# A change to a kernel

A Trainium2 kernel in Tile. Each change is traced through the code before it is run; then its result is given, and at the end why.

## The inputs

From the reference program:

~~~python
D_MODEL = 1024
BATCH = 1
SEQ = 512
DEPTH = 1
PLE_DIM = 256
D_MIX = D_MODEL
CONV_WIDTH = D_MIX // 2
CONV_HEADS = 8
POOL_WIDTH = D_MIX - CONV_WIDTH
POOL_WINDOWS = (2, 4, 8, 16)
POOL_GROUP = POOL_WIDTH // len(POOL_WINDOWS)
IN_PROJ_WIDTH = 3 * CONV_WIDTH + POOL_WIDTH
CONV_K = 3
PEER_HEADS = 8
PEER_QDIM = 256
PEER_HALF = PEER_QDIM // 2
N_KEYS = 128
N_EXPERTS = N_KEYS * N_KEYS
PEER_TOPK = 16
TOKEN_BLOCK = 128
EPS = 1e-6
kernel_name = "hybrid_conv_pool_peer_block"
_drawn_inputs = setup_inputs
def setup_inputs(seed: int = 0) -> dict:
    key = jax.random.key(seed)
    ks = jax.random.split(key, 20)
    f32 = jnp.float32
    def nrm(k, shape, scale):
        return jax.random.normal(k, shape, f32) * scale
    def gain(k, shape):
        return 1.0 + 0.05 * jax.random.normal(k, shape, f32)
    return {
        "x": nrm(ks[0], (BATCH, SEQ, D_MODEL), 1.0),
        "p": nrm(ks[1], (DEPTH, BATCH, SEQ, PLE_DIM), 1.0),
        "g_mix": gain(ks[2], (DEPTH, D_MODEL)),
        "w_in": nrm(ks[3], (DEPTH, D_MODEL, IN_PROJ_WIDTH), D_MODEL ** -0.5),
        "conv_w": nrm(ks[4], (DEPTH, CONV_K, CONV_WIDTH), CONV_K ** -0.5),
        "pool_w": nrm(ks[5], (DEPTH, len(POOL_WINDOWS), POOL_GROUP, POOL_GROUP), POOL_GROUP ** -0.5),
        "pool_scale": gain(ks[6], (DEPTH, POOL_WIDTH)),
        "w_o": nrm(ks[7], (DEPTH, D_MIX, D_MODEL), D_MIX ** -0.5),
        "g_ffn": gain(ks[8], (DEPTH, D_MODEL)),
        "w_q": nrm(ks[9], (DEPTH, D_MODEL, PEER_HEADS * PEER_QDIM), D_MODEL ** -0.5),
        "sub_keys": nrm(ks[10], (DEPTH, PEER_HEADS, 2, N_KEYS, PEER_HALF), PEER_HALF ** -0.5),
        "expert_u": nrm(ks[11], (DEPTH, N_EXPERTS, D_MODEL), D_MODEL ** -0.5),
        "expert_v": nrm(ks[12], (DEPTH, N_EXPERTS, D_MODEL), PEER_HEADS ** -0.5),
        "g_ple": gain(ks[13], (DEPTH, D_MODEL)),
        "w_ple_gate": nrm(ks[14], (DEPTH, D_MODEL, D_MODEL), D_MODEL ** -0.5),
        "w_ple_proj": nrm(ks[15], (DEPTH, PLE_DIM, D_MODEL), PLE_DIM ** -0.5),
        "g_final": gain(ks[16], (D_MODEL,)),
    }
def setup_inputs(seed=0):
    import zlib
    import numpy as np
    out = dict(_drawn_inputs(seed))
    spreads = {}
    factors = {'g_ple': 7.703}
    for name, (base, spread) in spreads.items():
        noise = np.random.default_rng([zlib.crc32(name.encode()), seed]).standard_normal(out[name].shape)
        drawn = base * np.exp(spread * noise) if base else spread * noise
        out[name] = __import__('jax').numpy.asarray(drawn.astype(out[name].dtype))
    for name, factor in factors.items():
        out[name] = (out[name] * factor).astype(out[name].dtype)
    return out
~~~

## The kernel

This version passes the check below.

~~~python
from contextlib import ExitStack
import concourse.bass as bass
import concourse.tile as tile
from concourse import mybir
from concourse._compat import with_exitstack
F32 = mybir.dt.float32
F32R = mybir.dt.float32r
F16 = mybir.dt.float16
I32 = mybir.dt.int32
U32 = mybir.dt.uint32
AF = mybir.ActivationFunctionType
OP = mybir.AluOpType
AX = mybir.AxisListType
P = 128
T = 512
NT = T // P
D = 1024
DC = D // P
H = 8
K = 16
NE = 128
ND = 3
TD = ND * P
TG = 32
NTG = TD // TG
OB = 8
EPS = 1e-6
GS = 2.0 ** 14
LOW = -3.0e38
WINDOWS = (2, 4, 8, 16)
PAD = 8
NB = 76
NR = 8
NG = 24
PRE = 2
SLACK = 3
AHEAD_G = 2
G_END = 6
LAG = 2
GB = 3
AHEAD = 600
LEAD = 3
OHB = 2
GGB = 2
URB = 2
G_START = 10
G_RATE1 = 0.7
RATES = (1.5, 3.3, 2.8)
MAIN_ORDER = ((ND, 0, 99), (0, 0, 99), (1, 0, 99), (2, 0, 99))
SEGS = [(0, 1, 16), (1, 1, 8), (2, 1, 5), (3, 1, 4), (4, 1, 3), (5, 3, 2), (8, 8, 1)]
NCAND = sum(n * b for _, n, b in SEGS)
@with_exitstack
def block_kernel(ctx: ExitStack, tc: tile.TileContext, x, pT_in, g_cols, w_in, conv_w, pool_w,
                 pool_scale, w_o, g_ffn, w_q, keysT, u_rows, u_blk, v_rows, g_ple, w_gate, w_proj,
                 g_final, inv_cnt, iota_rep, iota_c, ident_in, out):
    nc = tc.nc
    PS = bass.MemoryType.PSUM
    consts = ctx.enter_context(tc.tile_pool(name="consts", bufs=1))
    dram = ctx.enter_context(tc.tile_pool(name="dram", bufs=1, space=bass.MemoryType.DRAM))
    small = ctx.enter_context(tc.tile_pool(name="small", bufs=2))
    sbx = ExitStack()
    xpool = sbx.enter_context(tc.tile_pool(name="xt", bufs=1))
    sh = ExitStack()
    hpool = sh.enter_context(tc.tile_pool(name="h", bufs=1, side="right"))
    A_d = dram.tile([NE // 4, P, 4 * TD], F32, name="A_d")
    G_d = dram.tile([(NE - NG) // 4, P, NTG, 4 * TG], F32, name="G_d")
    ple_d = dram.tile([NT, P, D], F32, name="ple_d")
    h_d = dram.tile([NT, P, D], F32, name="h_d")
    h = hpool.tile([P, NT, D], F32, name="h")
    def const(name, ap, shape, dt=F32):
        c = consts.tile(shape, dt, name=name)
        nc.sync.dma_start(c, ap)
        return c
    def bcast(ap):
        return bass.AP(tensor=ap.tensor, offset=ap.offset, ap=[[0, P], [1, D]])
    iotar = consts.tile([P, 2, P, OB], F16, name="iotar")
    act = consts.tile([P, P], F32, name="act")
    eidx = consts.tile([P, P], I32, name="eidx")
    gate3 = consts.tile([P, P], F32, name="gate3")
    xrow = consts.tile([P, D], F32, name="xrow")
    def split_ld(src, hi, lo):
        nc.scalar.activation(hi, src, AF.Copy)
        nc.vector.tensor_tensor(lo, src, hi.bitcast(F32), op=OP.subtract)
    def rstd(src, scratch, parts=None):
        ss = small.tile([P, 1], F32, name="ss")
        if parts is None:
            nc.scalar.activation(scratch, src, AF.Square, accum_out=ss)
        else:
            nc.vector.tensor_tensor(ss, parts[:, 0:1], parts[:, 1:2], op=OP.add)
        ms = small.tile([P, 1], F32, name="ms")
        nc.vector.tensor_scalar(ms, ss, 1.0 / D, EPS, op0=OP.mult, op1=OP.add)
        sq = small.tile([P, 1], F32, name="sq")
        nc.scalar.activation(sq, ms, AF.Sqrt)
        r = small.tile([P, 1], F32, name="r")
        nc.vector.reciprocal(r, sq)
        t = small.tile([P, 1], F32, name="nt")
        nc.vector.tensor_tensor(t, r, r, op=OP.mult)
        nc.vector.tensor_tensor(t, t, ms, op=OP.mult)
        nc.vector.tensor_scalar(t, t, -0.5, 1.5, op0=OP.mult, op1=OP.add)
        r2 = small.tile([P, 1], F32, name="r2", bufs=4)
        nc.vector.tensor_tensor(r2, r, t, op=OP.mult)
        return r2
    def mm3(ps, lh, ll, rh, rl, start, stop):
        nc.tensor.matmul(ps, lh, rh, start=start, stop=False)
        nc.tensor.matmul(ps, lh, rl, start=False, stop=False)
        nc.tensor.matmul(ps, ll, rh, start=False, stop=stop)
    ss_ = ExitStack()
    psx = ExitStack()
    psum = psx.enter_context(tc.tile_pool(name="psA", bufs=1, space=PS))
    def xT_chunk(gi, rows, hi, lo, c):
        ps = psum.tile([P, T], F32, name="tp" if c % 2 else "g", bufs=2)
        for t in range(NT):
            nc.tensor.transpose(ps[:, t * P:(t + 1) * P], rows[t][:, c * P:(c + 1) * P], ident)
        g = gcol[:, gi, c:c + 1]
        nc.scalar.activation(hi[:, c], ps, AF.Copy, scale=g)
        nc.vector.scalar_tensor_tensor(lo[:, c], ps, g, hi[:, c].bitcast(F32), op0=OP.mult, op1=OP.subtract)
    def xT_tiles():
        return (xpool.tile([P, DC, T], F32R, name="xH"), xpool.tile([P, DC, T], F32R, name="xL"))
    st = ExitStack()
    wpool = st.enter_context(tc.tile_pool(name="w", bufs=2, side="right"))
    xsp = st.enter_context(tc.tile_pool(name="xsp", bufs=4, side="right"))
    sm = ExitStack()
    mpool = sm.enter_context(tc.tile_pool(name="mix", bufs=1, side="right"))
    wk = sm.enter_context(tc.tile_pool(name="wk", bufs=2, side="right"))
    def norm_rows(t):
        sc = xsp.tile([P, D], F32, name="xs")
        r = rstd(h[:, t], sc)
        nc.vector.tensor_scalar(sc, h[:, t], r, None, op0=OP.mult)
        return sc
    def piece_dma(w, c0):
        raw = wpool.tile([P, DC, 256], F32, name="wraw")
        nc.sync.dma_start(raw, w[:, c0:c0 + 256].rearrange("(c p) n -> p c n", p=P))
        return raw
    def piece_hl():
        return (wpool.tile([P, DC, 256], F32R, name="wH"), wpool.tile([P, DC, 256], F32R, name="wL"))
    def piece(w, c0):
        raw = piece_dma(w, c0)
        hl = piece_hl()
        split_ld(raw, *hl)
        return hl
    def projT(w, xh, xl, b):
        ps = psum.tile([P, T], F32, name="acc", bufs=4)
        for c in range(DC):
            s = slice(b * P, (b + 1) * P)
            mm3(ps, w[0][:, c, s], w[1][:, c, s], xh[:, c], xl[:, c], c == 0, c == DC - 1)
        return ps
    pT = wk.tile([P, 2, T], F32, name="pT", bufs=1)
    nc.sync.dma_start(pT, pT_in.rearrange("(c p) n -> p c n", p=P))
    wp = {}
    def ple_w(hf):
        wp[hf] = wk.tile([P, 2, 512], F32, name="wp", bufs=2)
        nc.sync.dma_start(wp[hf], w_proj[:, hf * 512:(hf + 1) * 512].rearrange("(c p) n -> p c n", p=P))
    def ple(t, hf):
        o = wk.tile([P, 512], F32, name="pleo", bufs=4)
        ps = psum.tile([P, T], F32, name="acc", bufs=4)
        for c in range(2):
            nc.tensor.matmul(ps, pT[:, c, t * P:(t + 1) * P], wp[hf][:, c], start=c == 0, stop=c == 1)
        nc.scalar.activation(o, ps, AF.Copy)
        nc.sync.dma_start(ple_d[t][:, hf * 512:(hf + 1) * 512], o)
    order = [6, 7, 2, 4, 0, 3, 5, 1]
    pieces = {}
    start = ExitStack()
    start.enter_context(tc.manual_schedule())
    warm = small.tile([P, 1], F32, name="warm")
    nc.vector.memset(warm, 1.0)
    nc.scalar.activation(warm, warm, AF.Sqrt)
    ple_w(0)
    nc.sync.dma_start(h[:, 0], x[:P])
    ident = const("ident", ident_in, [P, P])
    gcol = const("gcol", g_cols, [P, 2, DC])
    for t in range(1, NT):
        nc.sync.dma_start(h[:, t], x[t * P:(t + 1) * P])
    raw0 = piece_dma(w_in, order[0] * 256)
    raw1 = piece_dma(w_in, order[1] * 256)
    xs = []
    for t in range(NT):
        xs.append(norm_rows(t))
        if t:
            ple(t - 1, 0)
    ple(NT - 1, 0)
    cw = const("cw", conv_w, [P, 4, 3])
    psc = const("psc", pool_scale, [P, 4])
    pw = wk.tile([P, 4, P], F32, name="pw", bufs=1)
    nc.sync.dma_start(pw, pool_w.rearrange("g c d -> c g d"))
    inv = wk.tile([P, 4, T], F32, name="inv", bufs=1)
    nc.sync.dma_start(inv, bass.AP(tensor=inv_cnt.tensor, offset=inv_cnt.offset, ap=[[0, P], [T, 4], [1, T]]))
    w0, w1 = piece_hl(), piece_hl()
    pieces[order[0]], pieces[order[1]] = w0, w1
    xh, xl = xT_tiles()
    first = [psum.tile([P, T], F32, name="acc", bufs=4) for _ in range(2)]
    for c in range(DC + LEAD):
        if c < DC:
            split_ld(raw0[:, c], w0[0][:, c], w0[1][:, c])
            xT_chunk(0, xs, xh, xl, c)
        d = c - LEAD
        if d >= 0:
            split_ld(raw1[:, d], w1[0][:, d], w1[1][:, d])
            for b in range(2):
                s = slice(b * P, (b + 1) * P)
                mm3(first[b], w0[0][:, d, s], w0[1][:, d, s], xh[:, d], xl[:, d], d == 0, d == DC - 1)
    start.close()
    steps = const("steps", bass.AP(tensor=iota_c.tensor, offset=iota_c.offset,
                                   ap=[[0, P], [K * H, 3], [H, K], [1, H]]), [P, 3, K, H], F16)
    ple_w(1)
    nc.sync.dma_start(iotar.rearrange("p a b c -> p (a b c)"), bass.AP(tensor=iota_rep.tensor, offset=iota_rep.offset,
                                     ap=[[0, P], [1, 2 * P * OB]]))
    mixH = mpool.tile([P, DC, T], F32R, name="mixH")
    mixL = mpool.tile([P, DC, T], F32R, name="mixL")
    def pool_group(g, ps):
        n = PAD + T + PAD
        u = wk.tile([P, n], F32, name="pu", bufs=1)
        nc.vector.memset(u[:, :PAD], 0.0)
        nc.vector.memset(u[:, PAD + T:], 0.0)
        nc.scalar.activation(u[:, PAD:PAD + T], ps, AF.Copy)
        sa = wk.tile([P, n], F32, name="psa", bufs=1)
        sb = wk.tile([P, n], F32, name="psb", bufs=1)
        nc.vector.tensor_tensor(sa[:, 1:n], u[:, 0:n - 1], u[:, 1:n], op=OP.add)
        cur, oth, lo, hi = sa, sb, 1, n
        d = 1
        for _ in range(g):
            nlo, nhi = lo + d, hi - d
            nc.vector.tensor_tensor(oth[:, nlo:nhi], cur[:, nlo - d:nhi - d], cur[:, nlo + d:nhi + d], op=OP.add)
            cur, oth, lo, hi, d = oth, cur, nlo, nhi, d * 2
        m = wk.tile([P, T], F32, name="pm", bufs=1)
        nc.vector.tensor_tensor(m, cur[:, PAD:PAD + T], inv[:, g], op=OP.mult)
        nc.vector.tensor_tensor(m, m, u[:, PAD:PAD + T], op=OP.subtract)
        y = psum.tile([P, T], F32, name="tp", bufs=2)
        nc.tensor.matmul(y, pw[:, g], m, start=True, stop=True)
        sc = psc[:, g:g + 1]
        nc.scalar.activation(mixH[:, 4 + g], y, AF.Copy, scale=sc)
        nc.vector.scalar_tensor_tensor(mixL[:, 4 + g], y, sc, mixH[:, 4 + g].bitcast(F32), op0=OP.mult,
                                       op1=OP.subtract)
    cbuf, zbuf = {}, {}
    for k, pc in enumerate(order):
        w = pieces.pop(pc)
        if k == 0:
            pass
        elif k + 1 < len(order):
            pieces[order[k + 1]] = piece(w_in, order[k + 1] * 256)
        else:
            pieces["o0"] = piece(w_o, 0)
        for b in range(2):
            ps = projT(w, xh, xl, b) if k else first[b]
            blk = 2 * pc + b
            kind, g = divmod(blk, 4)
            if kind == 3:
                pool_group(g, ps)
            elif kind == 1:
                cbuf[g] = wk.tile([P, T], F32, name="cb")
                nc.scalar.activation(cbuf[g], ps, AF.Copy)
            elif kind == 2:
                z = wk.tile([P, T + 2], F32, name="zb", bufs=1)
                nc.vector.memset(z[:, 0:1], 0.0)
                nc.vector.memset(z[:, T + 1:], 0.0)
                nc.vector.tensor_tensor(z[:, 1:T + 1], cbuf[g], ps, op=OP.mult)
                y = wk.tile([P, T], F32, name="yb")
                nc.vector.tensor_scalar(y, z[:, 0:T], cw[:, g, 0:1], None, op0=OP.mult)
                nc.vector.scalar_tensor_tensor(y, z[:, 1:T + 1], cw[:, g, 1:2], y, op0=OP.mult, op1=OP.add)
                nc.vector.scalar_tensor_tensor(y, z[:, 2:T + 2], cw[:, g, 2:3], y, op0=OP.mult, op1=OP.add)
                zbuf[g] = y
            else:
                m = wk.tile([P, T], F32, name="cm", bufs=1)
                nc.vector.tensor_tensor(m, zbuf[g], ps, op=OP.mult)
                split_ld(m, mixH[:, g], mixL[:, g])
    corder = [4, 5, 6, 7, 0, 1, 2, 3]
    for qd in range(4):
        w = pieces.pop("o%d" % qd)
        if qd < 3:
            pieces["o%d" % (qd + 1)] = piece(w_o, (qd + 1) * 256)
        else:
            pieces["q0"] = piece(w_q, 0)
        for t in range(NT):
            ps = psum.tile([P, T], F32, name="acc", bufs=4)
            ts = slice(t * P, (t + 1) * P)
            for ci, c in enumerate(corder):
                mm3(ps[:, :256], mixH[:, c, ts], mixL[:, c, ts], w[0][:, c], w[1][:, c], ci == 0, ci == DC - 1)
            hs = h[:, t, qd * 256:(qd + 1) * 256]
            nc.vector.tensor_tensor(hs, hs, ps[:, :256], op=OP.add)
    for t in range(NT):
        ple(t, 1)
    sm.close()
    ub = sbx.enter_context(tc.tile_pool(name="ub", reuse_waits="tile", bufs=3))
    tk = ss_.enter_context(tc.tile_pool(name="tk", bufs=1, reuse_waits="tile"))
    wk = st.enter_context(tc.tile_pool(name="wk2", bufs=2, side="right", reuse_waits="tile"))
    keys = wk.tile([P, 2 * H, P], F32, name="keys", bufs=1)
    nc.sync.dma_start(keys, keysT)
    for t in range(NT):
        nc.sync.dma_start(h_d[t], h[:, t])
    xs = [norm_rows(t) for t in range(NT)]
    xh, xl = xT_tiles()
    for c in range(DC):
        xT_chunk(1, xs, xh, xl, c)
    gfb = xsp.tile([P, D], F32, name="xs")
    nc.sync.dma_start(gfb, bcast(g_ffn))
    nc.vector.tensor_tensor(xrow, xs[ND], gfb, op=OP.mult)
    def topk_tasks(t):
        d = {}
        def head(hd, s2):
            if hd == 0:
                d["v"] = tk.tile([P, 2, H, K], F32, name="tv", bufs=NT)
                d["i"] = tk.tile([P, 2, H, K], U32, name="ti", bufs=NT)
            for p in range(2):
                s = s2[:, p, :]
                v, ix = d["v"][:, p, hd], d["i"][:, p, hd]
                tmp = tk.tile([P, P], F32, name="ttmp", bufs=2)
                nc.vector.max(v[:, 0:8], s)
                nc.vector.match_replace(tmp, v[:, 0:8], s, LOW)
                nc.vector.max(v[:, 8:16], tmp)
                nc.vector.max_index(ix[:, 0:8], v[:, 0:8], s)
                nc.vector.max_index(ix[:, 8:16], v[:, 8:16], tmp)
        def cands():
            f = tk.tile([P, 2, K, H], F16, name="tf")
            nc.vector.tensor_copy(f, d["i"].rearrange("p a h k -> p a k h"))
            df = tk.tile([P, 2, K, H], F16, name="tdf", bufs=2)
            nc.vector.tensor_copy(df[:, :, 0], f[:, :, 0])
            nc.vector.tensor_tensor(df[:, :, 1:], f[:, :, 1:], f[:, :, :K - 1], op=OP.subtract)
            d["df"] = df
            d["cv"] = tk.tile([P, H, NCAND], F32, name="tcv")
            src, off = d["v"], 0
            for a0, na, nb in SEGS:
                o = d["cv"][:, :, off:off + na * nb].rearrange("p h (a b) -> p h a b", b=nb)
                nc.vector.tensor_tensor(
                    o, src[:, 0, :, a0:a0 + na, None].to_broadcast([P, H, na, nb]),
                    src[:, 1, :, None, 0:nb].to_broadcast([P, H, na, nb]), op=OP.add)
                off += na * nb
            d["ts"] = tk.tile([P, H, K], F32, name="tts")
            d["pos"] = tk.tile([P, H, K], U32, name="tpos")
        def second(hd):
            c = d["cv"][:, hd]
            v, ix = d["ts"][:, hd], d["pos"][:, hd]
            tmp = tk.tile([P, NCAND], F32, name="tt50", bufs=2)
            nc.vector.max(v[:, 0:8], c)
            nc.vector.match_replace(tmp, v[:, 0:8], c, LOW)
            nc.vector.max(v[:, 8:16], tmp)
            nc.vector.max_index(ix[:, 0:8], v[:, 0:8], c)
            nc.vector.max_index(ix[:, 8:16], v[:, 8:16], tmp)
        def soft():
            ts = d["ts"]
            nc.vector.tensor_tensor(ts, ts, d["mx"].to_broadcast([P, H, K]), op=OP.subtract)
            nc.scalar.activation(ts, ts, AF.Exp)
            sm = tk.tile([P, H], F32, name="tsm")
            nc.vector.tensor_reduce(sm, ts, axis=AX.X, op=OP.add)
            nc.vector.reciprocal(sm, sm)
            if t < ND:
                nc.vector.tensor_scalar(sm, sm, GS, None, op0=OP.mult)
                d["g"] = tk.tile([P, P], F32, name="tg")
            else:
                d["g"] = gate3
            nc.vector.tensor_tensor(d["g"].rearrange("p (k h) -> p h k", h=H), ts,
                                    sm[:, :, None].to_broadcast([P, H, K]), op=OP.mult)
        def premax():
            d["mx"] = tk.tile([P, H, 1], F32, name="tmx")
            nc.vector.tensor_copy(d["mx"], d["ts"][:, :, 0:1])
            d["pf"] = tk.tile([P, K, H], F16, name="tpf")
            nc.vector.tensor_copy(d["pf"], d["pos"].rearrange("p h k -> p k h"))
        sh4 = [P, K, K, H]
        def reached(pos, n):
            c = tk.tile(sh4, F16, name="tcmp")
            nc.vector.tensor_tensor(c, pos[:, None].to_broadcast(sh4), steps[:, n, :, None].to_broadcast(sh4),
                                    op=OP.is_ge)
            return c
        def total(c, w, o):
            m = tk.tile(sh4, F16, name="tmul")
            nc.vector.tensor_tensor(m, c, w[:, :, None].to_broadcast(sh4), op=OP.mult)
            n = K // 2
            while n > 1:
                nc.vector.tensor_tensor(m[:, :n], m[:, :n], m[:, n:2 * n], op=OP.add)
                n //= 2
            nc.vector.tensor_tensor(o, m[:, 0], m[:, 1], op=OP.add)
        def decode_i():
            d["ij"] = tk.tile([P, 2, K, H], F16, name="tij16")
            c = reached(d["pf"], 0)
            total(c, d["df"][:, 0], d["ij"][:, 0])
            off = tk.tile([P, K, H], F16, name="toff")
            total(c, steps[:, 1], off)
            nc.vector.tensor_tensor(off, d["pf"], off, op=OP.subtract)
            d["off"] = off
        def decode_j():
            total(reached(d["off"], 2), d["df"][:, 1], d["ij"][:, 1])
        def finish():
            ij = tk.tile([P, 2, P], F32, name="tij")
            nc.vector.tensor_copy(ij, d["ij"].rearrange("p a k h -> p a (k h)"))
            if t == ND:
                nc.vector.scalar_tensor_tensor(eidx, ij[:, 0], float(NE), ij[:, 1], op0=OP.mult, op1=OP.add)
                return
            ps = psum.tile([P, T], F32, name="tp", bufs=2)
            for n, src in enumerate((ij[:, 0], ij[:, 1], d["g"])):
                nc.tensor.transpose(ps[:, n * P:(n + 1) * P], src, ident)
            tr = gb.tile([P, 4, P], F16, name="tr")
            nc.vector.tensor_copy(tr[:, 0:3].rearrange("p a b -> p (a b)"), ps[:, :3 * P])
            nc.vector.tensor_tensor(tr[:, 3], ps[:, 2 * P:3 * P], tr[:, 2], op=OP.subtract)
            d["tr"] = tr
        def onehot(b):
            tr = d["tr"]
            s = slice(b * OB, (b + 1) * OB)
            sh = [P, P, OB]
            oh = gb.tile([P, 2] + sh[1:], F16, name="oh", bufs=OHB)
            gg = gb.tile([P, 2] + sh[1:], F16, name="gg", bufs=GGB)
            sh = [P, 2] + sh[1:]
            nc.vector.tensor_tensor(oh, iotar, tr[:, 0:2, None, s].to_broadcast(sh),
                                    op=OP.is_equal)
            nc.vector.tensor_tensor(gg, oh[:, 0:1].to_broadcast(sh), tr[:, 2:4, None, s].to_broadcast(sh),
                                    op=OP.mult)
            if b % (TG // OB) == 0:
                d["st"] = gb.tile([P, NE - NG, TG], F32, name="stage")
            for q in range(OB // 4):
                ps = psum.tile([P, T], F32, name="g", bufs=2)
                for j in range(4):
                    n = q * 4 + j
                    o = ps[:, j * P:(j + 1) * P]
                    nc.tensor.matmul(o, oh[:, 1, :, n], gg[:, 0, :, n], start=True, stop=False)
                    nc.tensor.matmul(o, oh[:, 1, :, n], gg[:, 1, :, n], start=False, stop=True)
                c0 = (b * OB + q * 4) % TG
                t0 = t * P + b * OB + q * 4
                pv = ps.rearrange("p (t i) -> p t i", t=4)
                nc.scalar.activation(gres[:, :, t0:t0 + 4].rearrange("p i t -> p t i"), pv[:, :, :NG], AF.Copy,
                                     scale=1.0 / GS)
                nc.scalar.activation(d["st"][:, :, c0:c0 + 4].rearrange("p i t -> p t i"), pv[:, :, NG:], AF.Copy,
                                     scale=1.0 / GS)
            if (b + 1) % (TG // OB) == 0:
                tg = (t * P + b * OB) // TG
                nc.scalar.dma_start(G_d[:, :, tg].rearrange("g p n -> p g n"),
                                    d["st"].rearrange("p (g i) t -> p g (i t)", i=4))
        heads[t] = head
        tasks = [(2.2, cands)]
        tasks += [(0.65, lambda hd=hd: second(hd)) for hd in range(H)]
        tasks.append((0.3, premax))
        tasks.append((6.2, decode_i))
        tasks.append((3.6, decode_j))
        tasks.append((1.0, soft))
        tasks.append((1.5, finish))
        if t < ND:
            tasks += [(2.3, lambda b=b: onehot(b)) for b in range(P // OB)]
        return tasks
    heads = {}
    lists = {t: topk_tasks(t) for t in range(NT)}
    for hd in range(H):
        w = pieces.pop("q%d" % hd)
        if hd + 1 < H:
            pieces["q%d" % (hd + 1)] = piece(w_q, (hd + 1) * 256)
        qb = []
        for b in range(2):
            ps = projT(w, xh, xl, b)
            qs = wk.tile([P, T], F32, name="cb" if b else "yb")
            nc.scalar.activation(qs, ps, AF.Copy)
            qb.append(qs)
        sh_ = wk.tile([P, NT, 2, P], F32, name="s", bufs=3)
        for tp in range(2):
            ps = psum.tile([P, T], F32, name="tp", bufs=2)
            for ti in range(2):
                for b in range(2):
                    t = 2 * tp + ti
                    o = (2 * ti + b) * P
                    nc.tensor.matmul(ps[:, o:o + P], qb[b][:, t * P:(t + 1) * P], keys[:, 2 * hd + b],
                                     start=True, stop=True)
            nc.scalar.activation(sh_[:, 2 * tp:2 * tp + 2],
                                 ps.rearrange("p (t b k) -> p t b k", t=2, b=2), AF.Copy)
        for t in (ND, 0, 1, 2):
            heads[t](hd, sh_[:, t])
    st.close()
    sh.close()
    gat = ctx.enter_context(tc.tile_pool(name="gat", side="right", reuse_waits="tile", bufs=GB))
    phr = ExitStack()
    grp = phr.enter_context(tc.tile_pool(name="grp", bufs=1, side="right", reuse_waits="tile"))
    gres = grp.tile([P, NG, TD], F32, name="gres")
    a4p = phr.enter_context(tc.tile_pool(name="a4p", side="right", reuse_waits="tile", bufs=-(-NR // 4)))
    phg = ExitStack()
    gb = phg.enter_context(tc.tile_pool(name="gb", side="right", reuse_waits="tile", bufs=2))
    def fetch(table, k):
        g = gat.tile([P, D], F32, name="gr")
        nc.gpsimd.indirect_dma_start(out=g, out_offset=None, in_=table,
                                     in_offset=bass.IndirectOffsetOnAxis(ap=eidx[:, k:k + 1], axis=0))
        return g
    accs = {}
    done = [0]
    rows = {}
    def gather(n=1, pin=False):
        for _ in range(n):
            k = done[0]
            if k >= 2 * P:
                return
            done[0] += 1
            for kk in range(k, min(k + AHEAD_G, 2 * P)):
                if kk not in rows:
                    rows[kk] = fetch(u_rows if kk < P else v_rows, kk % P)
            g = rows[k]
            if k < P:
                ins = nc.vector.scalar_tensor_tensor(g, g, 1.0, xrow, op0=OP.mult, op1=OP.mult,
                                                     accum_out=act[:, k:k + 1])
            else:
                accg = accs["g"]
                ins = nc.vector.scalar_tensor_tensor(accg, g, gate3[:, k - P:k - P + 1], accg, op0=OP.mult,
                                                     op1=OP.add)
            if pin:
                tc.keep_in_program_order(ins)
            if k == P - 1:
                nc.sync.dma_start(xrow, h_d[ND])
                nc.scalar.activation(act, act, AF.Gelu_apprx_tanh)
                nc.vector.tensor_tensor(gate3, gate3, act, op=OP.mult)
    ublk, vblk, wblk = {}, {}, {}
    def u_dma(i):
        if i < NE:
            raw = ub.tile([P, DC, P], F32, name="uraw", bufs=URB)
            nc.sync.dma_start(raw, u_blk[i])
            ublk[i] = [raw, None, None]
    def u_h(i):
        if i < NE:
            ublk[i][1] = ub.tile([P, DC, P], F32R, name="uH")
            nc.scalar.activation(ublk[i][1], ublk[i][0], AF.Copy)
    def u_l(i):
        if i < NE:
            raw, uh, _ = ublk[i]
            ublk[i][2] = ub.tile([P, DC, P], F32R, name="uL")
            nc.vector.tensor_tensor(ublk[i][2], raw, uh.bitcast(F32), op=OP.subtract)
    def v_dma(n):
        if n < NE:
            i = (n + NB - NR) % NE
            raw = vb.tile([P, D], F32, name="vraw")
            nc.sync.dma_start(raw, v_rows[i * P:(i + 1) * P])
            vblk[n] = [raw, None, None]
    def v_h(n):
        if n < NE:
            vblk[n][1] = vb.tile([P, D], F32R, name="vH")
            nc.scalar.activation(vblk[n][1], vblk[n][0], AF.Copy)
    def v_l(n):
        if n < NE:
            raw, vh, _ = vblk[n]
            vblk[n][2] = vb.tile([P, D], F32R, name="vL")
            nc.vector.tensor_tensor(vblk[n][2], raw, vh.bitcast(F32), op=OP.subtract)
    def score(ps, i):
        _, uh, ul = ublk.pop(i)
        for c in range(DC):
            mm3(ps[:, :TD], uh[:, c], ul[:, c], xh[:, c, :TD], xl[:, c, :TD], c == 0, c == DC - 1)
    main = []
    for t, n0, n1 in MAIN_ORDER:
        main += lists[t][n0:n1]
    total_m = sum(c for c, _ in main)
    mi = 0
    spent = 0.0
    quads = {}
    def prep_u(i):
        u_dma(i)
        with tc.high_priority(AHEAD):
            u_h(i)
            u_l(i)
    prep_u(0)
    prep_u(1)
    for i in range(NB):
        prep_u(i + 2)
        if i % 4 == 0:
            a4 = a4p.tile([P, 4, NTG, TG], F32, name="a4")
            quads[i // 4] = a4
        ps = psum.tile([P, T], F32, name="acc", bufs=4)
        score(ps, i)
        nc.scalar.activation(a4[:, i % 4].rearrange("p g t -> p (g t)"), ps[:, :TD], AF.Gelu_apprx_tanh)
        if i % 4 == 3 and i < NB - NR:
            nc.scalar.dma_start(A_d[i // 4], a4.rearrange("p a g t -> p (a g t)"))
        while mi < len(main) and spent < (i + 1) * total_m / (NB - SLACK):
            spent += main[mi][0]
            main[mi][1]()
            mi += 1
        gather(max(0, int((i + 1 - G_START) * G_RATE1) - done[0]), True)
    phg.close()
    psx.close()
    ss_.close()
    vs = ExitStack()
    vb = vs.enter_context(tc.tile_pool(name="vb", reuse_waits="tile", bufs=3))
    wq = vs.enter_context(tc.tile_pool(name="wq", reuse_waits="tile", bufs=2))
    psum = ctx.enter_context(tc.tile_pool(name="psB", bufs=1, space=PS, reuse_waits="tile"))
    acc = {}
    accs["g"] = xrow
    pools, glob = {}, {}
    NF = NE - NB
    NS = NR + NF
    WQ = {}
    def new_quad(q):
        wh = wq.tile([P, 4, TD], F32R, name="wH")
        wl = wq.tile([P, 4, TD], F32R, name="wL")
        if 4 * q < NR:
            aq = quads[(NB - NR) // 4 + q]
        else:
            aq = wq.tile([P, 4, NTG, TG], F32, name="aq")
        WQ[q] = aq, wh, wl
        if 4 * q >= NS:
            nc.sync.dma_start(aq.rearrange("p i g t -> p (i g t)"), A_d[q - NS // 4])
    def load_g(q):
        if NG <= 4 * q < NE:
            gq = pools["gq"].tile([P, NTG, 4, TG], F32, name="gq", bufs=2)
            nc.sync.dma_start(gq.rearrange("p g i t -> p (g i t)"),
                              G_d[q - NG // 4].rearrange("p g n -> p (g n)"))
            glob[q] = gq
    def w_mult(n):
        q, j = divmod(n, 4)
        aq = WQ[q][0]
        g = gres[:, n].rearrange("p (g t) -> p g t", t=TG) if n < NG else glob[q][:, :, j, :]
        nc.vector.tensor_tensor(aq[:, j], aq[:, j], g, op=OP.mult)
    def w_h(n):
        aq, wh, _ = WQ[n // 4]
        nc.scalar.activation(wh[:, n % 4], aq[:, n % 4].rearrange("p g t -> p (g t)"), AF.Copy)
    def w_l(n):
        aq, wh, wl = WQ[n // 4]
        nc.vector.tensor_tensor(wl[:, n % 4], aq[:, n % 4].rearrange("p g t -> p (g t)"),
                                wh[:, n % 4].bitcast(F32), op=OP.subtract)
    def mix(n, ts):
        (_, vh, vl), (_, wh, wl) = vblk[n], WQ[n // 4]
        for t in ts:
            s0 = slice(t * P, (t + 1) * P)
            for hf in range(2):
                s1 = slice(hf * 512, (hf + 1) * 512)
                mm3(acc[t][hf], wh[:, n % 4, s0], wl[:, n % 4, s0], vh[:, s1], vl[:, s1], n == 0, n == NE - 1)
    def acts(n):
        ps = psum.tile([P, T], F32, name="u", bufs=2)
        score(ps, n + NB - NR)
        return ps
    def gelu(n, ps):
        aq = WQ[n // 4][0] if n // 4 in WQ else quads[(NB - NR + n) // 4]
        nc.scalar.activation(aq[:, n % 4].rearrange("p g t -> p (g t)"), ps[:, :TD],
                             AF.Gelu_apprx_tanh)
    rate = [0.0]
    def quota(r):
        rate[0] += r
        n = int(rate[0])
        rate[0] -= n
        return n
    wg_h = {}
    def wg(hf, c):
        if hf == 0:
            return wg_h["H"][:, c], wg_h["L"][:, c]
        return wg_h[c // 2][:, c % 2], wg_h[4 + c // 2][:, c % 2]
    def gate_dma(c):
        if c == 0:
            wg_h["H"] = xpool.tile([P, DC, 512], F32R, name="xH")
            wg_h["L"] = xpool.tile([P, DC, 512], F32R, name="xL")
            for n, tag in enumerate(["uraw"] * 2 + ["uH"] * 3 + ["uL"] * 3):
                wg_h[n] = ub.tile([P, 2, 512], F32R, name=tag, bufs=URB if tag == "uraw" else 3)
        raw = tl.tile([P, D], F32, name="tH", bufs=2)
        nc.sync.dma_start(raw, w_gate[c * P:(c + 1) * P])
        wg_h["r", c] = raw
    def gate_split(c):
        raw = wg_h["r", c]
        for hf in range(2):
            split_ld(raw[:, hf * 512:(hf + 1) * 512], *wg(hf, c))
    ms = ExitStack()
    ms.enter_context(tc.manual_schedule())
    def u_of(n):
        return n + NB - NR
    for n in range(3):
        v_dma(n)
    u_dma(NB + 2)
    u_dma(NB + 3)
    new_quad(0)
    if NR % 4 == 0:
        new_quad(NR // 4)
    for n in range(2):
        v_h(n)
        w_mult(n)
        w_h(n)
        v_l(n)
        w_l(n)
        v_dma(n + 3)
    heldU = {}
    for m in range(PRE):
        heldU[m] = acts(NR + m)
        if m == 0:
            for t in range(ND):
                acc[t] = [psum.tile([P, T], F32, name="o%d%d" % (t, hf)) for hf in range(2)]
        u_h(NB + m + 2)
        u_l(NB + m + 2)
        u_dma(NB + m + 4)
        gelu(NR + m, heldU[m])
    LAST = 3
    left = None
    for n in range(NE - LAST):
        m = n + LAG
        i = n - NS
        if m < NR:
            r = RATES[0]
        elif m < NG:
            r = RATES[1]
        elif m < NS:
            r = RATES[2]
        else:
            if left is None:
                left = 2 * P - done[0]
            r = left / (NE - NS - G_END) if i < NE - NS - G_END else 2 * P
        q = quota(r)
        if n + 4 == NG:
            phr.close()
            pools["gq"] = ctx.enter_context(tc.tile_pool(name="gq", side="right", reuse_waits="tile", bufs=2))
            tl = ctx.enter_context(tc.tile_pool(name="tl", bufs=1, side="right", reuse_waits="tile"))
            gpb = tl.tile([P, D], F32, name="gpb")
            gfin = tl.tile([P, D], F32, name="gfin")
        if m % 4 == 0:
            if m // 4 not in WQ and 4 * (m // 4) < NS:
                new_quad(m // 4)
            qn = m // 4 + 1
            if n + 4 >= NG:
                for k in (m // 4, qn):
                    if k not in glob:
                        load_g(k)
            if 4 * qn >= NS and qn not in WQ and 4 * qn < NE:
                new_quad(qn)
        fu = NR + PRE <= m < NS
        if fu:
            ps = acts(m)
            u_h(u_of(m) + 2)
        if not fu and m < NE:
            w_mult(m)
        gather(q >= 1)
        if fu:
            u_l(u_of(m) + 2)
            u_dma(u_of(m) + 4)
        v_h(n + 2)
        if not fu and m < NE:
            w_h(m)
        gather(q >= 2)
        v_l(n + 2)
        v_dma(n + 5)
        if not fu and m < NE:
            w_l(m)
        gather(max(0, q - 2))
        if fu:
            gelu(m, ps)
            w_mult(m)
            w_h(m)
            w_l(m)
        mix(n, range(ND))
        if 16 <= i < 48 and i % 4 == 0:
            gate_dma((i - 16) // 4)
        if 17 <= i < 49 and i % 4 == 1:
            gate_split((i - 16) // 4)
        if i == 48:
            nc.sync.dma_start(gpb, bcast(g_ple))
            nc.sync.dma_start(gfin, bcast(g_final))
    v_h(NE - 1)
    v_l(NE - 1)
    for m in range(NE - LAST + LAG, NE):
        w_mult(m)
        w_h(m)
        w_l(m)
    ms.close()
    HS = [slice(0, 512), slice(512, 1024)]
    st_t = {}
    def tail_pre(t):
        pl = vb.tile([P, D], F32, name="vraw")
        nc.sync.dma_start(pl, ple_d[t])
        h3 = accs["g"]
        if t < ND:
            h3 = gat.tile([P, D], F32, name="gr")
            nc.sync.dma_start(h3, h_d[t])
            for hf in range(2):
                nc.vector.tensor_tensor(h3[:, HS[hf]], h3[:, HS[hf]], acc[t][hf], op=OP.add)
        xn = pools["gq"].tile([P, D], F32, name="gq", bufs=2)
        r = rstd(h3, xn)
        hi = tl.tile([P, DC, P], F32R, name="tH", bufs=2)
        lo = tl.tile([P, DC, P], F32R, name="tL", bufs=2)
        for hf in range(2):
            nc.vector.scalar_tensor_tensor(xn[:, HS[hf]], h3[:, HS[hf]], r, gpb[:, HS[hf]], op0=OP.mult, op1=OP.mult)
            ps = psum.tile([P, T], F32, name="u", bufs=2)
            for c in range(4):
                cc = hf * 4 + c
                nc.tensor.transpose(ps[:, c * P:(c + 1) * P], xn[:, cc * P:(cc + 1) * P], ident)
            hs = hi[:, hf * 4:hf * 4 + 4].rearrange("p a b -> p (a b)")
            nc.scalar.activation(hs, ps, AF.Copy)
            nc.vector.tensor_tensor(lo[:, hf * 4:hf * 4 + 4].rearrange("p a b -> p (a b)"), ps,
                                    hs.bitcast(F32), op=OP.subtract)
        st_t[t] = pl, h3, hi, lo
    def tail_post(t, bank):
        pl, h3, hi, lo = st_t[t]
        sg = wq.tile([P, D], F32, name="aq")
        ss = small.tile([P, 2], F32, name="ss2")
        ot = pools["gq"].tile([P, D], F32, name="gq", bufs=2)
        for hf in range(2):
            s = HS[hf]
            ps = psum.tile([P, T], F32, name=bank % hf, bufs=2 if bank == "u" else 1)
            for c in range(DC):
                mm3(ps, hi[:, c], lo[:, c], *wg(hf, c), c == 0, c == DC - 1)
            nc.scalar.activation(sg[:, s], ps, AF.Sigmoid)
            nc.vector.tensor_tensor(sg[:, s], sg[:, s], pl[:, s], op=OP.mult)
            nc.vector.tensor_tensor(sg[:, s], sg[:, s], h3[:, s], op=OP.add)
            nc.scalar.activation(ot[:, s], sg[:, s], AF.Square, accum_out=ss[:, hf:hf + 1])
        r = rstd(None, None, ss)
        for hf in range(2):
            nc.vector.scalar_tensor_tensor(ot[:, HS[hf]], sg[:, HS[hf]], r, gfin[:, HS[hf]], op0=OP.mult, op1=OP.mult)
            nc.sync.dma_start(out[t * P:(t + 1) * P, HS[hf]], ot[:, HS[hf]])
    def last(t):
        for n in range(NE - LAST, NE):
            mix(n, [t])
    last(0)
    tail_pre(ND)
    last(1)
    tail_pre(0)
    last(2)
    tail_post(ND, "o0%d")
    tail_pre(1)
    tail_post(0, "o1%d")
    tail_pre(2)
    tail_post(1, "o2%d")
    tail_post(2, "o0%d")
    vs.close()
    sbx.close()
_ARGS = ["x", "pT", "g_cols", "w_in", "conv_w", "pool_w", "pool_scale", "w_o", "g_ffn", "w_q", "keysT", "u_rows",
         "u_blk", "v_rows", "g_ple", "w_gate", "w_proj", "g_final", "inv_cnt", "iota_rep", "iota_c", "ident"]
def kernel(**inputs):
    import numpy as np
    import concourse.bacc as bacc
    from concourse.bass_utils import run_bass_kernel_spmd
    a = {k: np.asarray(v) for k, v in inputs.items()}
    f = np.float32
    def cols(v, n):
        return v.reshape(n, P).T
    tpos = np.arange(T)
    starts = np.cumsum([0] + [b for _, n, b in SEGS for _ in range(n)])[:K]
    inv = np.stack([f(1) / (np.minimum(tpos + w // 2, T) - np.maximum(tpos - w // 2, 0)).astype(f) for w in WINDOWS])
    arr = {
        "x": a["x"][0],
        "pT": a["p"][0, 0].T,
        "g_cols": np.stack([cols(a["g_mix"][0], DC), cols(a["g_ffn"][0], DC)], axis=1),
        "w_in": a["w_in"][0],
        "conv_w": a["conv_w"][0].reshape(3, 4, P).transpose(2, 1, 0),
        "pool_w": a["pool_w"][0],
        "pool_scale": cols(a["pool_scale"][0], 4),
        "w_o": a["w_o"][0],
        "g_ffn": a["g_ffn"][0],
        "w_q": a["w_q"][0],
        "keysT": a["sub_keys"][0].transpose(3, 0, 1, 2).reshape(P, 2 * H, P),
        "u_rows": a["expert_u"][0],
        "u_blk": a["expert_u"][0].reshape(NE, P, DC, P).transpose(0, 3, 2, 1),
        "v_rows": a["expert_v"][0],
        "g_ple": a["g_ple"][0],
        "w_gate": a["w_ple_gate"][0],
        "w_proj": a["w_ple_proj"][0],
        "g_final": a["g_final"],
        "inv_cnt": inv,
        "iota_rep": np.repeat(np.concatenate([(np.arange(P) + NB - NR) % P, np.arange(P)]).astype(np.float16), OB),
        "iota_c": np.repeat(np.stack([starts, np.diff(starts, prepend=0), np.arange(K)]).astype(np.float16), H, axis=1),
        "ident": np.eye(P, dtype=f),
    }
    nc = bacc.Bacc("TRN2", target_bir_lowering=False, num_devices=1)
    arrays, args = {}, []
    for n in _ARGS:
        v = np.ascontiguousarray(arr[n])
        arrays["in_" + n] = v
        args.append(nc.dram_tensor("in_" + n, v.shape, mybir.dt.from_np(v.dtype), kind="ExternalInput").ap())
    args.append(nc.dram_tensor("out_0", (T, D), F32, kind="ExternalOutput").ap())
    with tile.TileContext(nc, schedule_with_timeline_sim=True) as tc:
        block_kernel(tc, *args)
    r = run_bass_kernel_spmd(nc, [arrays], core_ids=[0])
    return r.results[0]["out_0"].reshape(1, T, D)
~~~

## The check

Each version is built for the chip and then run in the instruction-level simulator with its race detector on. The run must end, and the outputs must be finite and agree with the reference within bounds. A version can fail by a data race, a semaphore race, a deadlock, NaN or inf, wrong values, a read of memory that it has not written, or a refusal by the build. The simulator fills memory that was never written with NaN and refuses most reads of bytes that still belong to an earlier tile. Tile gives a tile its slot at its first write; tiles of one tag take their slots in the order in which the code first writes them, while other ready work may be reordered; a deadlock over slots is found when the kernel is built.

## Change 1, to the kernel above

~~~diff
--- before.py
+++ after.py
@@ -81,25 +81,23 @@
     def split_ld(src, hi, lo):
         nc.scalar.activation(hi, src, AF.Copy)
         nc.vector.tensor_tensor(lo, src, hi.bitcast(F32), op=OP.subtract)
-    def rstd(src, scratch, parts=None):
-        ss = small.tile([P, 1], F32, name="ss")
-        if parts is None:
-            nc.scalar.activation(scratch, src, AF.Square, accum_out=ss)
-        else:
-            nc.vector.tensor_tensor(ss, parts[:, 0:1], parts[:, 1:2], op=OP.add)
-        ms = small.tile([P, 1], F32, name="ms")
-        nc.vector.tensor_scalar(ms, ss, 1.0 / D, EPS, op0=OP.mult, op1=OP.add)
+    def rsqrt(ms):
         sq = small.tile([P, 1], F32, name="sq")
         nc.scalar.activation(sq, ms, AF.Sqrt)
         r = small.tile([P, 1], F32, name="r")
         nc.vector.reciprocal(r, sq)
         t = small.tile([P, 1], F32, name="nt")
-        nc.vector.tensor_tensor(t, r, r, op=OP.mult)
-        nc.vector.tensor_tensor(t, t, ms, op=OP.mult)
+        nc.vector.scalar_tensor_tensor(t, r, ms, r, op0=OP.mult, op1=OP.mult)
         nc.vector.tensor_scalar(t, t, -0.5, 1.5, op0=OP.mult, op1=OP.add)
         r2 = small.tile([P, 1], F32, name="r2", bufs=4)
         nc.vector.tensor_tensor(r2, r, t, op=OP.mult)
         return r2
+    def rstd(src, scratch):
+        ss = small.tile([P, 1], F32, name="ss")
+        nc.scalar.activation(scratch, src, AF.Square, accum_out=ss)
+        ms = small.tile([P, 1], F32, name="ms")
+        nc.vector.tensor_scalar(ms, ss, 1.0 / D, EPS, op0=OP.mult, op1=OP.add)
+        return rsqrt(ms)
     def mm3(ps, lh, ll, rh, rl, start, stop):
         nc.tensor.matmul(ps, lh, rh, start=start, stop=False)
         nc.tensor.matmul(ps, lh, rl, start=False, stop=False)
@@ -161,7 +159,7 @@
     pieces = {}
     start = ExitStack()
     start.enter_context(tc.manual_schedule())
-    warm = small.tile([P, 1], F32, name="warm")
+    warm = consts.tile([P, 1], F32, name="warm")
     nc.vector.memset(warm, 1.0)
     nc.scalar.activation(warm, warm, AF.Sqrt)
     ple_w(0)
@@ -738,10 +736,10 @@
         w_mult(m)
         w_h(m)
         w_l(m)
-    ms.close()
     HS = [slice(0, 512), slice(512, 1024)]
-    st_t = {}
-    def tail_pre(t):
+    QS = [slice(0, 512), slice(512, 768), slice(768, 1024)]
+    st_t, fin_t = {}, {}
+    def tail_norm(t):
         pl = vb.tile([P, D], F32, name="vraw")
         nc.sync.dma_start(pl, ple_d[t])
         h3 = accs["g"]
@@ -752,10 +750,14 @@
                 nc.vector.tensor_tensor(h3[:, HS[hf]], h3[:, HS[hf]], acc[t][hf], op=OP.add)
         xn = pools["gq"].tile([P, D], F32, name="gq", bufs=2)
         r = rstd(h3, xn)
+        for hf in range(2):
+            nc.vector.scalar_tensor_tensor(xn[:, HS[hf]], h3[:, HS[hf]], r, gpb[:, HS[hf]], op0=OP.mult, op1=OP.mult)
+        st_t[t] = pl, h3, xn
+    def tail_T(t):
+        pl, h3, xn = st_t[t]
         hi = tl.tile([P, DC, P], F32R, name="tH", bufs=2)
         lo = tl.tile([P, DC, P], F32R, name="tL", bufs=2)
         for hf in range(2):
-            nc.vector.scalar_tensor_tensor(xn[:, HS[hf]], h3[:, HS[hf]], r, gpb[:, HS[hf]], op0=OP.mult, op1=OP.mult)
             ps = psum.tile([P, T], F32, name="u", bufs=2)
             for c in range(4):
                 cc = hf * 4 + c
@@ -765,38 +767,65 @@
             nc.vector.tensor_tensor(lo[:, hf * 4:hf * 4 + 4].rearrange("p a b -> p (a b)"), ps,
                                     hs.bitcast(F32), op=OP.subtract)
         st_t[t] = pl, h3, hi, lo
-    def tail_post(t, bank):
+    def tail_gate(t, bank, parts):
         pl, h3, hi, lo = st_t[t]
         sg = wq.tile([P, D], F32, name="aq")
-        ss = small.tile([P, 2], F32, name="ss2")
-        ot = pools["gq"].tile([P, D], F32, name="gq", bufs=2)
-        for hf in range(2):
-            s = HS[hf]
-            ps = psum.tile([P, T], F32, name=bank % hf, bufs=2 if bank == "u" else 1)
+        sq = wq.tile([P, D], F32, name="wH")
+        ss = small.tile([P, 3], F32, name="ss2")
+        for n, s in enumerate(parts):
+            hf, o = divmod(s.start, 512)
+            w = s.stop - s.start
+            if o == 0:
+                bk = psum.tile([P, T], F32, name=bank % hf)
+            ps = bk[:, :w] if n < 2 else psum.tile([P, T], F32, name="u", bufs=2)[:, :w]
             for c in range(DC):
-                mm3(ps, hi[:, c], lo[:, c], *wg(hf, c), c == 0, c == DC - 1)
+                wh, wl = wg(hf, c)
+                mm3(ps, hi[:, c], lo[:, c], wh[:, o:o + w], wl[:, o:o + w], c == 0, c == DC - 1)
             nc.scalar.activation(sg[:, s], ps, AF.Sigmoid)
+            if n == len(parts) - 1:
+                nc.scalar.activation(warm, warm, AF.Sqrt)
             nc.vector.tensor_tensor(sg[:, s], sg[:, s], pl[:, s], op=OP.mult)
             nc.vector.tensor_tensor(sg[:, s], sg[:, s], h3[:, s], op=OP.add)
-            nc.scalar.activation(ot[:, s], sg[:, s], AF.Square, accum_out=ss[:, hf:hf + 1])
-        r = rstd(None, None, ss)
-        for hf in range(2):
-            nc.vector.scalar_tensor_tensor(ot[:, HS[hf]], sg[:, HS[hf]], r, gfin[:, HS[hf]], op0=OP.mult, op1=OP.mult)
-            nc.sync.dma_start(out[t * P:(t + 1) * P, HS[hf]], ot[:, HS[hf]])
+            nc.scalar.activation(sq[:, s], sg[:, s], AF.Square, accum_out=ss[:, n:n + 1])
+            nc.vector.tensor_tensor(sg[:, s], sg[:, s], gfin[:, s], op=OP.mult)
+            m1 = small.tile([P, 1], F32, name="ms3", bufs=4)
+            if n == 0:
+                nc.vector.tensor_scalar(m1, ss[:, 0:1], 1.0 / D, EPS, op0=OP.mult, op1=OP.add)
+            else:
+                nc.vector.scalar_tensor_tensor(m1, ss[:, n:n + 1], 1.0 / D, m0, op0=OP.mult, op1=OP.add)
+            m0 = m1
+        fin_t[t] = sg, m0
+    def tail_out(t):
+        sg, ms_ = fin_t[t]
+        r = rsqrt(ms_)
+        ot = pools["gq"].tile([P, D], F32, name="gq", bufs=2)
+        nc.vector.tensor_scalar(ot[:, HS[0]], sg[:, HS[0]], r, None, op0=OP.mult)
+        nc.sync.dma_start(out[t * P:(t + 1) * P, HS[0]], ot[:, HS[0]])
+        nc.scalar.activation(ot[:, HS[1]], sg[:, HS[1]], AF.Copy, scale=r)
+        nc.scalar.dma_start(out[t * P:(t + 1) * P, HS[1]], ot[:, HS[1]])
     def last(t):
         for n in range(NE - LAST, NE):
             mix(n, [t])
+    tail_norm(ND)
     last(0)
-    tail_pre(ND)
+    tail_T(ND)
     last(1)
-    tail_pre(0)
+    tail_norm(0)
     last(2)
-    tail_post(ND, "o0%d")
-    tail_pre(1)
-    tail_post(0, "o1%d")
-    tail_pre(2)
-    tail_post(1, "o2%d")
-    tail_post(2, "o0%d")
+    tail_T(0)
+    tail_norm(1)
+    tail_norm(2)
+    tail_gate(ND, "o0%d", HS)
+    tail_T(1)
+    tail_out(ND)
+    tail_gate(0, "o1%d", HS)
+    tail_T(2)
+    tail_out(0)
+    tail_gate(1, "o2%d", HS)
+    tail_out(1)
+    tail_gate(2, "o0%d", QS)
+    tail_out(2)
+    ms.close()
     vs.close()
     sbx.close()
 _ARGS = ["x", "pT", "g_cols", "w_in", "conv_w", "pool_w", "pool_scale", "w_o", "g_ffn", "w_q", "keysT", "u_rows",
~~~

### Trace

1. The hunks in diff order.
 - `rstd` is split: `rsqrt(ms)` now holds the root and its Newton step; `rstd(src, scratch)` loses `parts`. Tags `ss`, `ms`, `sq`, `r`, `nt`, `r2` in `small`. Two DVE multiplies become one `scalar_tensor_tensor(t, r, ms, r)`.
 - `warm` moves from `small` to `consts`.
 - `ms.close()` moves from before the tail to after `tail_out(2)`, so the tail falls under `tc.manual_schedule()`.
 - `tail_pre` becomes `tail_norm` (tags `vraw`, `gr`, `gq`) and `tail_T` (tags `tH`, `tL`, PSUM `u`).
 - `tail_post` becomes `tail_gate` (tags `aq`, `wH`, `ss2`, `ms3`; banks `o..` and `u`; new split `QS`) and `tail_out` (tag `gq`, DMAs on sync and scalar).
 - The call order is rewritten: `tail_norm(ND)`, `last(0)`, `tail_T(ND)`, `last(1)`, `tail_norm(0)`, `last(2)`, `tail_T(0)`, `tail_norm(1)`, `tail_norm(2)`, `tail_gate(ND)`, and so on.

2. `rsqrt` values. The old code formed t = r·r, then t·ms. The new `scalar_tensor_tensor(t, r, ms, r, op0=OP.mult, op1=OP.mult)` forms (r·ms)·r, with `ms` as a `[P, 1]` scalar. The Trainium skill (VectorE) describes such a scalar as a `[P, 1]` operand read per partition. All three operands are SBUF, 128 partitions, starting in quadrant 0. The result is the same to rounding. This closes.

3. `warm`. It is written by `nc.vector.memset(warm, 1.0)` and then by `Sqrt`. The new later use `nc.scalar.activation(warm, warm, AF.Sqrt)` reads 1.0 and writes 1.0. In `consts` with its own name it is never recycled, so the late read finds its own bytes. The growth is tiny.

4. Mean square in `tail_gate`. With `HS`, trip n=0 gives m1 = ss0/D + EPS and m0 = m1. Trip n=1 gives ss1/D + m0. With `QS`, n=2 adds the third part. `m0` is not read at n=0, so the local name is bound before use. `ms3` has 4 buffers; a gate creates two or three, and the last is read by the following `tail_out`. In the order gate(ND), out(ND), gate(0), out(0), gate(1), out(1), gate(2), no live one is displaced. `ss2` has two buffers and each tile dies within its gate. The formula matches the old one.

5. `QS` and the banks for t=2. n=0 has start 0: hf=0, o=0, w=512, bank `o00`. n=1 has start 512: hf=1, o=0, w=256, bank `o01`. n=2 has start 768: hf=1, o=256, w=256, a `u` tile. `wh[:, o:o + w]` stays within 512 columns of the `wg` half. The groups are in different tiles, so no `first_mm` of one clears another, the hazard the Trainium skill (PSUM) describes. Banks `o00`/`o01` were last read by gate(ND)'s sigmoids, issued earlier. Before that, `acc[0]` was read by `tail_norm(0)`, and `acc[1]`, `acc[2]` by `tail_norm(1)`, `tail_norm(2)`, all issued ahead of the first gate. This closes.

6. `tail_norm(ND)` before `last(0)`. It reads `accs["g"]`, which is `xrow`. The gathers all finish in the loop: once n ≥ NS, r = left/(NE−NS−G_END), and from i ≥ NE−NS−G_END = 128−60−6 = 62 the quota is 2P. The loop reaches n = 124, i = 64, so `done` reaches 2P. The accumulation is complete and issued first.

7. Slots under the manual order, tag `gq` (2 buffers). xn(ND) is read by `tail_T(ND)` before xn(0) and later xn tiles. xn(0) is read by `tail_T(0)` before `tail_norm(1)`. Then xn(1) and xn(2) are live together: exactly two. ot(ND) comes in `tail_out(ND)`, after `tail_T(1)` read xn(1). ot(0) comes after `tail_T(2)` read xn(2). ot(1) and ot(2) follow the output DMAs of ot(ND) and ot(0). This fits.

8. Tags `tH`/`tL` (2 buffers): hi(ND) and hi(0) are live; hi(1) comes in `tail_T(1)` after gate(ND) reads hi(ND); hi(2) after gate(0). Fits. Tag `gr` (GB = 3): the gathered rows are consumed, then h3(0), h3(1), h3(2) take three slots; ND uses `xrow`. Fits. Tag `aq` (2): the last quads were read by `w_l(127)` before any gate; sg(ND), sg(0), then sg(1) after `tail_out(ND)`. Fits. Tag `wH` (2): quad 31 is read by `last(2)`, which precedes the first gate. Each sq is scratch of 4096 bytes in a 6144-byte slot. Fits.

9. Tag `vraw`. The pool is `vb = vs.enter_context(tc.tile_pool(name="vb", reuse_waits="tile", bufs=3))`, and `pl = vb.tile([P, D], F32, name="vraw")` gives no `bufs` of its own. So there are three slots. The raw blocks 125, 126, 127 hold them at the end of the loop; their last readers `v_l(125)`, `v_l(126)`, `v_l(127)` are all issued before the tail, so the slots come free.
 The new tiles by call order are pl(ND), pl(0), pl(1), pl(2). The only reader of each is in its gate: `nc.vector.tensor_tensor(sg[:, s], sg[:, s], pl[:, s], op=OP.mult)`.
 Before `tail_gate(ND)`, the calls are `tail_norm(ND)`, `tail_norm(0)`, `tail_norm(1)`, `tail_norm(2)`: four tiles, none yet read. Four live tiles need four slots; there are three.

10. Can the fourth be served anyway? `nc.sync.dma_start(pl, ple_d[t])` for t=2 needs pl(ND)'s slot, released only after the two DVE multiplies of `tail_gate(ND)`. On the sync queue, the next instruction is `nc.sync.dma_start(h3, h_d[2])`, which waits behind it. On the DVE, the adds of `tail_norm(2)`, `h3[:, HS[hf]]` plus `acc[2][hf]`, need that load and stand ahead of gate(ND)'s multiplies. So pl(2) load → gate(ND) multiply → DVE adds of norm(2) → h_d[2] load → pl(2) load: a cycle.

11. Could reordering break the cycle? `ms.close()` now comes after `tail_out(2)`, so all these instructions lie inside `tc.manual_schedule()`. The loop it was already wrapped around places each `v_dma(n + 5)` after the `v_l(n + 2)` that frees its slot, consistent with instructions kept in written order. Its implementation is not printed; that is the remaining doubt. In the old order pre(ND), pre(0), post(ND), pre(1), post(0), pre(2), at most two pl tiles were live, and `ms` was closed already, so no such cycle arose.

12. Remaining places, briefly. `tail_out` uses `nc.scalar.activation(..., AF.Copy, scale=r)` with a `[P, 1]` scale, as `xT_chunk` does, and its store goes out from ACT on disjoint columns. `sg` times `gfin` comes after the `Square` that reads `sg`, a dependency Tile tracks. No fault found there.

13. Weighing. The only fault found is the `vraw` count: four live tiles over three slots in a fixed order, certain if the manual section keeps program order. It would be met when slots are assigned at build, before any value is computed. The forecast is a deadlock over the slot of pl(2) in `tail_norm(2)`.

Verdict before the run: it deadlocks (chance of passing: 8 in 100).

### Result

The version deadlocked.

~~~text
DeadlockException: Deadlock detected!
Tile vraw_13376 (needed by I-13377, InstDMACopy from kernel.py::744) is waiting for a slot of tag 'vraw' (without tag= or offset=, a tile's tag is its name) of pool 'vb' (bufs=3); all of that tag's slots are held by vraw_13228, vraw_13298, vraw_13354.
If the tiles on a line above must be live at the same time, raise bufs= for their tag or give some of them another tag.
  line 875, in kernel: with tile.TileContext(nc, schedule_with_timeline_sim=True) as tc:
~~~

## Trying a fix

Step 9 found this fault: vraw_13228, vraw_13298 and vraw_13354 fit pl(ND), pl(0) and pl(1), and vraw_13376, needed by I-13377, fits pl(2). Loading pl in `tail_T` leaves at most two live, without a fourth buffer or a new order of calls.

~~~diff
--- before.py
+++ after.py
@@ -741,6 +741,4 @@
     st_t, fin_t = {}, {}
     def tail_norm(t):
-        pl = vb.tile([P, D], F32, name="vraw")
-        nc.sync.dma_start(pl, ple_d[t])
         h3 = accs["g"]
         if t < ND:
@@ -753,7 +751,9 @@
         for hf in range(2):
             nc.vector.scalar_tensor_tensor(xn[:, HS[hf]], h3[:, HS[hf]], r, gpb[:, HS[hf]], op0=OP.mult, op1=OP.mult)
-        st_t[t] = pl, h3, xn
+        st_t[t] = h3, xn
     def tail_T(t):
-        pl, h3, xn = st_t[t]
+        h3, xn = st_t[t]
+        pl = vb.tile([P, D], F32, name="vraw")
+        nc.sync.dma_start(pl, ple_d[t])
         hi = tl.tile([P, DC, P], F32R, name="tH", bufs=2)
         lo = tl.tile([P, DC, P], F32R, name="tL", bufs=2)
~~~

`tail_T(1)` follows `tail_gate(ND)`, and `tail_T(2)` follows `tail_gate(0)`, so pl(2) can take the slot that pl(ND) has left. The load of h_d[2] no longer stands behind a blocked pl load. No space is added, and each pl is still loaded before its gate. The counts of `gq`, `tH`, `aq`, `wH` and `gr` stay within their buffers; the remaining risk is a later fault in the tail that the deadlock hid. Chance of passing: 88 in 100.

The patched version passed the check.

The pass confirms that loading `pl` in `tail_T` frees the tail from the deadlock, and no second fault showed; the patched version was not run on a chip. The patch cures the fault and keeps the hoisted norms. It gives up the early request of `ple_d`: the loads for 1 and 2 are now written after `tail_gate(ND)` and `tail_gate(0)`. Moving `tail_norm(2)` behind `tail_gate(ND, "o0%d", HS)` would bring the count to three, as many as the slots; no run tested that.

## Why change 1 failed

The rule comes from the message: a tile waits until a slot of its tag is free, so tiles that must be live together need as many slots. The earlier passing kernel also had three `vraw` slots, but its order `tail_pre(ND)`, `tail_pre(0)`, `tail_post(ND)` kept at most two `pl` tiles live, and `ms.close()` stood before the tail.

On a chip. The build stops while the instructions are being ordered, so no program exists and nothing reaches a chip.

The trace in hindsight. The forecast was right: steps 9 and 10 decided it. Step 6 is loose at "once n ≥ NS": the branch tests `m < NS` with `m = n + LAG`, so that rate already starts at n = 58, where i = -2; the conclusion that all gathers finish by n = 124 still holds. Step 11 left open how the manual section orders instructions, since that code is not printed; the deadlock bears out that the tail was not reordered out of the cycle. The trace named no second fault, and the patched version showed none.

To carry over. When a change hoists tile-creating calls ahead of the calls that read those tiles, count the live tiles of each tag at every call against its `bufs`. Where there are more, ask whether the read that frees a slot can still run before the waiting tile; a manually ordered section can rule that out.
